# A change to a kernel

A Trainium2 kernel in Tile. Each change is traced through the code before it is run; then its result is given, and at the end why.

## The inputs

From the reference program:

~~~python
D_MODEL = 2048
BATCH = 1
SEQ = 512
DEPTH = 1
DEC_BATCH = 8
DEC_SEQ = 4
PAST_LEN = 2048
PAGE_SIZE = 128
HEAD_DIM = 64
D_CONV = D_MODEL // 2
N_HEADS = (D_MODEL // 2) // HEAD_DIM
D_ATTN = N_HEADS * HEAD_DIM
D_MIX = D_CONV + D_ATTN
CONV_A_WIDTH = 31
DIL_PATTERNS = ((128, 1), (512, 4), (2048, 16))
WIN_MAX = max(w for w, _ in DIL_PATTERNS)
ROPE_THETA = 10000.0
D_FF = 5632
FFN_CONV_WIDTH = 3
EPS = 1e-6
NEG_INF = -1e30
kernel_name = 'hymba_conformer_dilated_convffn_step'
_drawn_inputs = setup_inputs
def setup_inputs(seed: int = 0) -> dict:
    key = jax.random.key(seed)
    ks = jax.random.split(key, 26)
    def nrm(k, shape, s):
        return jax.random.normal(k, shape, jnp.float32) * s
    wb = min(WIN_MAX, PAST_LEN)
    L = DEPTH
    return {
        'x_prompt': nrm(ks[0], (BATCH, SEQ, D_MODEL), 1.0),
        'x_sample': nrm(ks[1], (DEC_BATCH, DEC_SEQ, D_MODEL), 1.0),
        'cache_win_k': nrm(ks[2], (L, DEC_BATCH, wb, N_HEADS, HEAD_DIM), 1.0),
        'cache_win_v': nrm(ks[3], (L, DEC_BATCH, wb, N_HEADS, HEAD_DIM), 1.0),
        'state_conv_a': nrm(ks[4], (L, DEC_BATCH, CONV_A_WIDTH - 1, D_CONV), 0.5),
        'state_ffn_conv': nrm(ks[5], (L, DEC_BATCH, FFN_CONV_WIDTH - 1, 2 * D_FF), 0.5),
        'c_prompt': nrm(ks[6], (BATCH, D_MODEL), 1.0),
        'c_sample': nrm(ks[7], (DEC_BATCH, D_MODEL), 1.0),
        'norm_mix_g': 1.0 + nrm(ks[8], (L, D_MODEL), 0.02),
        'norm_ffn_g': 1.0 + nrm(ks[9], (L, D_MODEL), 0.02),
        'w_ada': nrm(ks[10], (L, D_MODEL, 6 * D_MODEL), 0.5 * D_MODEL ** -0.5),
        'b_ada': nrm(ks[11], (L, 6 * D_MODEL), 0.02),
        'w_in': nrm(ks[12], (L, D_MODEL, 2 * D_CONV + 3 * D_ATTN), D_MODEL ** -0.5),
        'conv_a_w': nrm(ks[13], (L, CONV_A_WIDTH, D_CONV), CONV_A_WIDTH ** -0.5),
        'conv_a_b': nrm(ks[14], (L, D_CONV), 0.02),
        'ln_a_g': 1.0 + nrm(ks[15], (L, D_CONV), 0.02),
        'ln_a_b': nrm(ks[16], (L, D_CONV), 0.02),
        'q_norm_g': 1.0 + nrm(ks[17], (L, HEAD_DIM), 0.02),
        'k_norm_g': 1.0 + nrm(ks[18], (L, HEAD_DIM), 0.02),
        'w_out': nrm(ks[19], (L, D_MIX, D_MODEL), D_MIX ** -0.5),
        'w_up': nrm(ks[20], (L, D_MODEL, 2 * D_FF), D_MODEL ** -0.5),
        'ffn_conv_w': nrm(ks[21], (L, FFN_CONV_WIDTH, 2 * D_FF), FFN_CONV_WIDTH ** -0.5),
        'ffn_conv_b': nrm(ks[22], (L, 2 * D_FF), 0.02),
        'w_down': nrm(ks[23], (L, D_FF, D_MODEL), D_FF ** -0.5),
    }
def setup_inputs(seed=0):
    import zlib
    import numpy as np
    out = dict(_drawn_inputs(seed))
    spreads = {}
    factors = {'norm_mix_g': 2.77,
     'norm_ffn_g': 2.921,
     'conv_a_b': 8.0,
     'ln_a_g': 8.0,
     'ln_a_b': 8.0,
     'q_norm_g': 8.0,
     'k_norm_g': 2.839,
     'ffn_conv_b': 8.0}
    for name, (base, spread) in spreads.items():
        noise = np.random.default_rng([zlib.crc32(name.encode()), seed]).standard_normal(out[name].shape)
        drawn = base * np.exp(spread * noise) if base else spread * noise
        out[name] = __import__('jax').numpy.asarray(drawn.astype(out[name].dtype))
    for name, factor in factors.items():
        out[name] = (out[name] * factor).astype(out[name].dtype)
    return out
~~~

## The kernel

This version passes the check below.

~~~python
from collections import deque
from contextlib import ExitStack
from functools import partial
from itertools import chain
import numpy as np
import concourse.bass as bass
import concourse.tile as tile
from concourse import mybir
F32 = mybir.dt.float32
F32R = mybir.dt.float32r
AF = mybir.ActivationFunctionType
ALU = mybir.AluOpType
AX = mybir.AxisListType
PSUM = bass.MemoryType.PSUM
P = 128
D = 2048
KT = D // P
SEQ = 512
DB = 8
DT = 4
HALF = 272
HP = 256
HS = 16
N_HEADS = 16
HD = 64
NP = N_HEADS // 2
DC = 1024
CT = DC // P
W_CONV = 31
D_FF = 5632
FT = D_FF // P
UT = 2 * FT
PAST = 2048
EPS = 1e-6
NEG = -1e30
PATTERNS = ((128, 1), (512, 4), (2048, 16))
NOLD = 896
NKEY = NOLD + DB * DT
USEG = 2 + SEQ
UW = USEG + DB * (2 + DT)
UN = UW - 2
CHUNK = 4
NCHUNK = FT // CHUNK
RAW_W = 3
RAW_S = 4
W_BUFS = 5
T_BUFS = 4
RATE = 1.85
TAPS = 4
SIDE2 = 4
SIDE3 = 1.4
ADA_STAGES = ([(q, 4 + q) for q in range(4)] + [(8, 9), (10, 11)] +
              [(12 + q, 16 + q) for q in range(4)] + [(20, 21), (22, 23)])
D2D = (PAST - DT) * DC // 8
OFF_IDENT, OFF_ONES, OFF_BLK = 0, 128, 256
OFF_HMASK = 384
C_SMALL = 392
C_ROPE = 2 * 2 * HALF
C_PM = 4 * P
C_SM = NKEY
def sample_positions():
    pos = np.arange(PAST)
    keep = (pos >= PAST - 512) | (pos % 16 < DT)
    return pos[keep]
def log_mult(delta):
    m = np.zeros(delta.shape, np.int64)
    for window, dil in PATTERNS:
        m += (delta >= 0) & (delta <= window) & (delta % dil == 0)
    return np.where(m > 0, 8.0 * np.log(np.maximum(m, 1)), NEG).astype(np.float32)
def token_positions():
    s = np.tile(PAST + np.arange(DT), DB // 2)
    return np.concatenate([np.arange(256), s, np.arange(256, 512), s])
def constants():
    small = np.zeros((P, C_SMALL), np.float32)
    small[:, OFF_IDENT:OFF_IDENT + P] = np.eye(P)
    small[:, OFF_ONES:OFF_ONES + P] = 1.0
    small[:, OFF_BLK:OFF_BLK + P] = np.kron(np.eye(2), np.ones((HD, HD)))
    rows = np.arange(P)
    small[:, OFF_HMASK:OFF_HMASK + 8] = ((rows // DT) % 8)[:, None] == np.arange(8)[None, :]
    half = HD // 2
    inv = np.float32(10000.0) ** (-np.arange(half, dtype=np.float32) / np.float32(half))
    ang = inv.astype(np.float32)[:, None] * token_positions().astype(np.float32)[None, :]
    cos, sin = np.cos(ang).astype(np.float32), np.sin(ang).astype(np.float32)
    rope = np.concatenate([np.tile(cos, (4, 1)), np.tile(np.concatenate([-sin, sin]), (2, 1))], axis=1)
    q = np.arange(P)
    pm = np.concatenate([log_mult(128 * (3 - b) + q[:, None] - q[None, :]) for b in range(4)], axis=1)
    t = rows % DT
    old = log_mult(PAST + t[:, None] - sample_positions()[None, :])
    b = rows // 16
    kb, kt = np.arange(DB * DT) // DT, np.arange(DB * DT) % DT
    new = np.where(b[:, None] == kb[None, :], log_mult(t[:, None] - kt[None, :]), np.float32(NEG))
    sm = np.concatenate([old, new], axis=1)
    return small, rope.astype(np.float32), pm.astype(np.float32), sm.astype(np.float32)
def build(ctx, tc, A):
    nc = tc.nc
    def pool(name, bufs=1, space=None, side=None, to=ctx):
        kw = {"name": name, "bufs": bufs}
        if space is not None:
            kw["space"] = space
        if side is not None:
            kw["side"] = side
        return to.enter_context(tc.tile_pool(**kw))
    pers = pool("pers")
    wp = pool("wp")
    hlp = pool("hlp")
    halfp = pool("halfp", bufs=2)
    ps_main = pool("ps_main", bufs=2, space=PSUM)
    def f32(p, shape, name, **kw):
        return p.tile(shape, F32, name=name, **kw)
    def main_ps():
        return ps_main.tile([P, 2, 512], F32, name="acc")
    def halves(t):
        return t[:, :, 0:HALF]
    def pv(t):
        return t[:, :, 0:HP]
    def sv(t):
        return t[:, :, HP:HALF]
    def sv4(t):
        return t[:, :, HP:HALF].rearrange("p c (b t) -> p c b t", t=DT)
    def strided(view, dims):
        return bass.AP(view.tensor, view.offset, [list(view.ap[0])] + dims)
    def per_batch(ap):
        return ap.rearrange("p (c b o) -> p c b o", c=2, o=1).broadcast_to([P, 2, DB // 2, DT])
    small = f32(pers, [P, C_SMALL], "small")
    nc.scalar.dma_start(small, A["c_small"])
    ident = small[:, OFF_IDENT:OFF_IDENT + P]
    ones = small[:, OFF_ONES:OFF_ONES + P]
    blk = small[:, OFF_BLK:OFF_BLK + P]
    hmask = small[:, OFF_HMASK:OFF_HMASK + 8]
    cin = f32(pers, [P, KT, 9], "cin")
    nc.scalar.dma_start(cin, A["cT"])
    params = f32(pers, [P, 96 + 2 * KT + 2], "params")
    nc.scalar.dma_start(params, A["params"])
    b_ada = params[:, 0:96]
    g_mix = params[:, 96:96 + KT]
    g_ffn = params[:, 96 + KT:96 + 2 * KT]
    cw = f32(pers, [P, CT, W_CONV + 3], "cw")
    nc.scalar.dma_start(cw, A["conv_a"])
    qkg = f32(pers, [P, 4], "qkg")
    nc.scalar.dma_start(qkg, A["qk_g"])
    eps_t = f32(pers, [P, 1], "eps_t")
    nc.vector.memset(eps_t, EPS)
    modT = f32(pers, [P, 96, 9], "modT")
    SH1, SC1, G1, SH2, SC2, G2 = (16 * i for i in range(6))
    silc = cin
    silu_ins = nc.scalar.activation(silc, cin, AF.Silu).ins
    def raw_tile():
        return wp.tile([P, 1024], F32, name="raw_s", bufs=RAW_S)
    def load_w(src):
        raw = wp.tile([P, 1024], F32, name="raw_w", bufs=RAW_W)
        ins = nc.sync.dma_start(raw, src).ins
        return raw.rearrange("p (u a m) -> p u a m", u=2, m=P), ins
    def split_w(r3):
        hi = wp.tile([P, 4, P], F32R, name="whi", bufs=3)
        lo = wp.tile([P, 4, P], F32R, name="wlo", bufs=3)
        split(hi, lo, r3)
        return hi, lo
    def mm3(out, whi, wlo, xhi, xlo, start, stop):
        prods = ((whi, xhi), (whi, xlo), (wlo, xhi))
        for i, (w, x) in enumerate(prods):
            for c in range(2):
                nc.tensor.matmul(out[:, c, 0:HALF], lhsT=w, rhs=x[:, c, :],
                                 start=start and i == 0, stop=stop and i == 2)
    def mm_unit(out, src, xhi, xlo, k0, start, stop):
        raw, ins = load_w(src)
        for u in range(2):
            hi, lo = split_w(raw[:, u])
            for a in range(4):
                k = 4 * u + a
                mm3(out, hi[:, a, :], lo[:, a, :], xhi[:, k0 + k], xlo[:, k0 + k],
                    start and k == 0, stop and k == 7)
        return ins
    def mm_pair_unit(outs, src, xhi, xlo, k0, start, stop):
        raw, _ = load_w(src)
        for u in range(2):
            hi, lo = split_w(raw[:, u])
            for a in range(4):
                k = 2 * u + a // 2
                mm3(outs[a % 2], hi[:, a, :], lo[:, a, :], xhi[:, k0 + k], xlo[:, k0 + k],
                    start and k == 0, stop and k == 3)
    def run(*gens):
        for g in gens:
            for _ in g:
                pass
    background = deque()
    pend = [iter(())]
    def tick(n):
        for _ in range(min(n, len(background))):
            background.popleft()()
    def interleave(main, side, rate, bg):
        due = 0.0
        for n, _ in enumerate(main):
            tick(bg)
            if n % 2:
                next(pend[0], None)
            due += rate
            while due >= 1.0:
                due -= 1.0
                next(side, None)
    def ada_stage(psp, tmp, s):
        ps = psp.tile([P, 512], F32, name="x", bufs=1)
        for kt in range(KT):
            t = raw_tile()
            nc.sync.dma_start(t, A["w_ada"][s, kt])
            for j in range(4):
                nc.tensor.matmul(ps[32 * j:32 * j + 9, 0:256], lhsT=silc[:, kt, :],
                                 rhs=t[:, 256 * j:256 * j + 256], start=kt == 0, stop=kt == KT - 1)
            yield
        st = tmp.tile([P, 256], F32, name="ast", bufs=1)
        nc.gpsimd.memset(st, 0.0)
        for j in range(4):
            nc.scalar.copy(st[32 * j:32 * j + 9, 0:256], ps[32 * j:32 * j + 9, 0:256])
        pt = psp.tile([P, 512], F32, name="m")
        for q in range(2):
            nc.tensor.transpose(pt[:, q * P:(q + 1) * P], st[:, q * P:(q + 1) * P], ident)
        pt_v = pt[:, 0:256].rearrange("p (s j x) -> p j s x", s=2, x=32)
        for u in range(2):
            t0 = 4 * ADA_STAGES[s][u]
            nc.vector.tensor_tensor(
                modT[:, t0:t0 + 4, :].rearrange("p (j s) r -> p j s r", j=2),
                pt_v[:, 2 * u:2 * u + 2, :, 0:9],
                b_ada[:, t0:t0 + 4].rearrange("p (j s o) -> p j s o", j=2, o=1).broadcast_to([P, 2, 2, 9]),
                op=ALU.add)
    def scale_fold(base, gains, k0, n):
        m = modT[:, base + k0:base + k0 + n, :]
        nc.vector.scalar_tensor_tensor(
            m, m, 1.0, gains[:, k0:k0 + n].rearrange("p (k o) -> p k o", o=1).broadcast_to([P, n, 9]),
            op0=ALU.add, op1=ALU.mult)
    def wtile(tmp):
        return tmp.tile([P, 2, HALF], F32, name="w", bufs=W_BUFS)
    def newton(dst, r, v, tmp, add, mul):
        a = wtile(tmp)
        nc.vector.scalar_tensor_tensor(a, v, add, r, op0=ALU.add, op1=ALU.mult)
        nc.vector.scalar_tensor_tensor(a, a, mul, r, op0=ALU.mult, op1=ALU.mult)
        nc.vector.scalar_tensor_tensor(dst, a, 1.5, r, op0=ALU.add, op1=ALU.mult)
    def rstd_from(ps, n, tmp, dst):
        r = wtile(tmp)
        nc.scalar.activation(r, halves(ps), AF.Ln, bias=eps_t[:, 0:1], scale=1.0 / n)
        nc.scalar.activation(r, r, AF.Exp, scale=-0.5)
        newton(dst, r, halves(ps), tmp, n * EPS, -0.5 / n)
    def sumsq(acc, src, tmp, first):
        if first:
            nc.scalar.activation(acc, src, AF.Square)
        else:
            sq = wtile(tmp)
            nc.scalar.activation(sq, src, AF.Square)
            nc.vector.tensor_tensor(acc, acc, sq, op=ALU.add)
    def ones_sum(ps, w, src, start=True, stop=True):
        for c in range(2):
            nc.tensor.matmul(ps[:, c, 0:HALF], lhsT=w, rhs=src[:, c, :], start=start, stop=stop)
    def modulated(xk, rstd, sc, sh, hi, lo, tmp):
        xn = wtile(tmp)
        nc.vector.tensor_tensor(xn, xk, rstd, op=ALU.mult)
        nc.scalar.activation(pv(xn), pv(xn), AF.Identity, bias=modT[:, sh, 0:1], scale=modT[:, sc, 0:1])
        nc.vector.tensor_tensor(sv4(xn), sv4(xn), per_batch(modT[:, sc, 1:9]), op=ALU.mult)
        nc.vector.tensor_tensor(sv4(xn), sv4(xn), per_batch(modT[:, sh, 1:9]), op=ALU.add)
        nc.scalar.copy(hi, xn)
        nc.vector.tensor_tensor(lo, xn, hi.bitcast(F32), op=ALU.subtract)
    def gated_add(dst, ps, gate, tmp):
        nc.vector.scalar_tensor_tensor(pv(dst), pv(ps), modT[:, gate, 0:1], pv(dst),
                                       op0=ALU.mult, op1=ALU.add)
        t = tmp.tile([P, 2, HS], F32, name="tg")
        nc.vector.tensor_tensor(t.rearrange("p c (b t) -> p c b t", t=DT), sv4(ps),
                                per_batch(modT[:, gate, 1:9]), op=ALU.mult)
        nc.vector.tensor_tensor(sv(dst), sv(dst), t, op=ALU.add)
    def split(hi, lo, src):
        nc.scalar.copy(hi, src)
        nc.vector.tensor_tensor(lo, src, hi.bitcast(F32), op=ALU.subtract)
    def hl_tiles():
        return (hlp.tile([P, KT, 2, HALF], F32R, name="hhi"), hlp.tile([P, KT, 2, HALF], F32R, name="hlo"))
    def half_tile():
        return halfp.tile([P, 8, 2, HALF], F32, name="half")
    mid = ctx.enter_context(ExitStack())
    psm = pool("psm", bufs=3, space=PSUM, to=mid)
    with tc.issue_after(silu_ins):
        nc.scalar.preload_act_table_set("natural_log_exp_and_others")
    b1 = mid.enter_context(ExitStack())
    wk = pool("wk", bufs=4, to=b1)
    w_in = A["w_in"]
    rope = f32(wk, [P, 2, 2, HALF], "rope", bufs=1)
    pm = f32(wk, [P, C_PM], "pm", bufs=1)
    mixO = mixA = None
    qs = f32(pers, [P, NP, 2, HS], "qs")
    kn = f32(pers, [P, NP, 2, HS], "kn")
    vn = f32(pers, [P, NP, 2, HS], "vn")
    r1 = mid.enter_context(ExitStack())
    part = f32(pool("partp", to=r1, side="right"), [P, 6, 2, HALF], "part")
    def qkr_tile():
        return wk.tile([P, 2, HALF], F32, name="qkr", bufs=4)
    xh = [half_tile(), half_tile()]
    for i in range(4):
        nc.sync.dma_start(xh[i // 2][:, 4 * (i % 2):4 * (i % 2) + 4], A["xT"][:, 4 * i:4 * i + 4])
    ssum = qkr_tile()
    for k in range(KT):
        sumsq(ssum, xh[k // 8][:, k % 8], wk, k == 0)
    rstd1 = qkr_tile()
    ps = main_ps()
    ones_sum(ps, ones, ssum)
    rstd_from(ps, D, wk, rstd1)
    hhi, hlo = hl_tiles()
    nc.scalar.dma_start(rope, A["c_rope"])
    nc.scalar.dma_start(pm, A["c_pm"])
    for s in range(4):
        run(ada_stage(psm, wk, s))
        scale_fold(SC1, g_mix, 4 * s, 4)
        for k in range(4 * s, 4 * s + 4):
            modulated(xh[k // 8][:, k % 8], rstd1, SC1 + k, SH1 + k, hhi[:, k], hlo[:, k], wk)
        for i in range(3):
            pss = [main_ps(), main_ps()]
            mm_pair_unit(pss, A["w_in0"][i, s], hhi, hlo, 4 * s, True, True)
            for j in range(2):
                dst = part[:, 2 * i + j]
                if s == 0:
                    nc.scalar.copy(dst, halves(pss[j]))
                else:
                    nc.vector.tensor_tensor(dst, halves(pss[j]), dst, op=ALU.add)
    mixO = half_tile()
    def qk_tile(src, n, dst_new, hp):
        sq = wtile(wk)
        nc.scalar.activation(sq, src, AF.Square)
        qg = wtile(wk)
        for s in range(4):
            a, b = 32 * s, 32 * (s ^ 1)
            nc.scalar.copy(qg[a:a + 32], src[b:b + 32])
        r = wtile(wk)
        ss = []
        for c in range(2):
            s_ps = psm.tile([P, 512], F32, name="m")
            nc.tensor.matmul(s_ps[:, 0:HALF], lhsT=blk, rhs=sq[:, c, :], start=True, stop=True)
            nc.scalar.activation(r[:, c], s_ps[:, 0:HALF], AF.Ln, bias=eps_t[:, 0:1], scale=1.0 / HD)
            ss.append(s_ps)
        nc.scalar.activation(r, r, AF.Exp, scale=-0.5)
        for c in range(2):
            nc.vector.scalar_tensor_tensor(sq[:, c], ss[c][:, 0:HALF], HD * EPS, r[:, c], op0=ALU.add, op1=ALU.mult)
        out = qkr_tile()
        nc.vector.scalar_tensor_tensor(out, src, qkg[:, n:n + 1], rope[:, 0], op0=ALU.mult, op1=ALU.mult)
        nc.vector.scalar_tensor_tensor(qg, qg, qkg[:, 2 + n:3 + n], rope[:, 1], op0=ALU.mult, op1=ALU.mult)
        nc.vector.scalar_tensor_tensor(sq, sq, -0.5 / HD, r, op0=ALU.mult, op1=ALU.mult)
        nc.vector.scalar_tensor_tensor(r, sq, 1.5, r, op0=ALU.add, op1=ALU.mult)
        nc.vector.tensor_tensor(out, out, qg, op=ALU.add)
        nc.vector.tensor_tensor(out, out, r, op=ALU.mult)
        nc.gpsimd.tensor_copy(dst_new[:, hp], sv(out))
        return out
    def attn_prompt(hp, qr, kr, vt):
        for qi in range(4):
            n = P * (qi + 1)
            pts = []
            for par in range(2):
                rows = slice(HD * par, HD * par + HD)
                s_ps = psm.tile([P, 512], F32, name="m")
                lq = qr[rows, qi // 2, P * (qi % 2):P * (qi % 2) + P]
                if qi == 3:
                    nc.tensor.matmul(s_ps, lhsT=lq, rhs=kr[rows, :, 0:HP], start=True, stop=True)
                else:
                    n0 = min(n, HP)
                    nc.tensor.matmul(s_ps[:, 0:n0], lhsT=lq, rhs=kr[rows, 0, 0:n0], start=True, stop=True)
                    if qi == 2:
                        nc.tensor.matmul(s_ps[:, HP:n], lhsT=lq, rhs=kr[rows, 1, 0:P], start=True, stop=True)
                p = wk.tile([P, 512], F32, name="t2k", bufs=T_BUFS)
                st = wk.tile([P, 3], F32, name="st", bufs=8)
                nc.vector.tensor_tensor_reduce(p[:, 0:n], s_ps[:, 0:n], pm[:, 512 - n:512], scale=1.0,
                                               scalar=-3.0e38, op0=ALU.add, op1=ALU.max, accum_out=st[:, 0:1])
                nc.vector.tensor_scalar(st[:, 1:2], st[:, 0:1], -0.125, None, op0=ALU.mult)
                nc.scalar.activation(p[:, 0:n], p[:, 0:n], AF.Exp, bias=st[:, 1:2], scale=0.125, accum_out=st[:, 2:3])
                nc.vector.reciprocal(st[:, 0:1], st[:, 2:3])
                nc.vector.tensor_scalar(p[:, 0:n], p[:, 0:n], st[:, 0:1], None, op0=ALU.mult)
                t_ps = psm.tile([P, 512], F32, name="m")
                for kj in range(qi + 1):
                    nc.tensor.transpose(t_ps[:, P * kj:P * kj + P], p[:, P * kj:P * kj + P], ident)
                pt = wk.tile([P, 512], F32, name="t2k", bufs=T_BUFS)
                nc.scalar.copy(pt[:, 0:n], t_ps[:, 0:n])
                pts.append(pt)
            o_ps = psm.tile([P, 512], F32, name="m")
            for kj in range(qi + 1):
                for par in range(2):
                    rows = slice(HD * par, HD * par + HD)
                    nc.tensor.matmul(o_ps[rows, 0:P], lhsT=vt[:, kj, rows],
                                     rhs=pts[par][:, P * kj:P * kj + P], start=kj == 0, stop=kj == qi,
                                     skip_group_check=True)
            nc.scalar.copy(mixO[:, hp, qi // 2, P * (qi % 2):P * (qi % 2) + P], o_ps[:, 0:P])
            yield
    def project(t):
        if t < 6:
            return part[:, t]
        ps = main_ps()
        mm_unit(ps, w_in[t, 0], hhi, hlo, 0, True, False)
        yield
        mm_unit(ps, w_in[t, 1], hhi, hlo, 8, False, True)
        src = wtile(wk)
        nc.scalar.copy(src, halves(ps))
        yield
        return src
    def qkv(hp):
        src = yield from project(3 * hp)
        qr = qk_tile(src, 0, qs, hp)
        src = yield from project(3 * hp + 1)
        kr = qk_tile(src, 1, kn, hp)
        nc.scalar.dma_start(A["o_k_p"][hp], pv(kr))
        vT = yield from project(3 * hp + 2)
        nc.scalar.dma_start(A["o_v_p"][hp], pv(vT))
        nc.gpsimd.tensor_copy(vn[:, hp], sv(vT))
        run(pend[0])
        vt = wk.tile([P, 4, P], F32, name="vt", bufs=1)
        t_ps = psm.tile([P, 512], F32, name="m")
        for kj in range(4):
            nc.tensor.transpose(t_ps[:, P * kj:P * kj + P],
                                vT[:, kj // 2, P * (kj % 2):P * (kj % 2) + P], ident)
        nc.scalar.copy(vt.rearrange("p a b -> p (a b)"), t_ps)
        pend[0] = attn_prompt(hp, qr, kr, vt)
        yield
    def finish_attention():
        yield from pend[0]
    def ada_rest(stages, psp, tmp):
        for s in stages:
            yield from ada_stage(psp, tmp, s)
    def gate_tile(ps_g):
        sig = wtile(wk)
        sig_ins = nc.scalar.activation(sig, halves(ps_g), AF.Sigmoid).ins
        with tc.issue_after(sig_ins):
            nc.scalar.preload_act_table_set("natural_log_exp_and_others")
        return sig
    def conv_tile(i, ps_v, sig):
        g_p = r2p.tile([P, 30 + SEQ], F32, name="g_p", bufs=2)
        g_s = r2p.tile([P, DB, 30 + DT], F32, name="g_s", bufs=2)
        nc.gpsimd.memset(g_p[:, 0:30], 0.0)
        nc.scalar.dma_start(g_s, A["state_a"][i])
        nc.vector.tensor_tensor(g_p[:, 30:].rearrange("p (c n) -> p c n", c=2), pv(ps_v), pv(sig), op=ALU.mult)
        nc.vector.tensor_tensor(g_s.rearrange("p (c b) w -> p c b w", c=2)[:, :, :, 30:],
                                sv4(ps_v), sv4(sig), op=ALU.mult)
        acc = mixA[:, i]
        pa = pv(acc)
        def win(j):
            return g_p[:, j:j + SEQ].rearrange("p (c n) -> p c n", c=2)
        def tap(j):
            nc.vector.scalar_tensor_tensor(pa, win(j), cw[:, i, j:j + 1], pa, op0=ALU.mult, op1=ALU.add)
        def sample(c):
            pr = wk.tile([P, 4, DT, W_CONV + 1], F32, name="t2k", bufs=T_BUFS)
            win_s = strided(g_s[:, 4 * c:4 * c + 4, :], [[30 + DT, 4], [1, DT], [1, W_CONV]])
            taps = cw[:, i, 0:W_CONV].rearrange("p (a o j) -> p a o j", a=1, o=1).broadcast_to([P, 4, DT, W_CONV])
            nc.vector.tensor_tensor(pr[:, :, :, 0:W_CONV], win_s, taps, op=ALU.mult)
            nc.vector.tensor_reduce(sv4(acc)[:, c], pr[:, :, :, 0:W_CONV], axis=AX.X, op=ALU.add)
            if c:
                nc.vector.tensor_scalar(sv(acc), sv(acc), cw[:, i, W_CONV:W_CONV + 1], None, op0=ALU.add)
                nc.scalar.dma_start(A["o_ca_s"][i], g_s)
        nc.scalar.activation(pa, win(0), AF.Identity, bias=cw[:, i, W_CONV:W_CONV + 1], scale=cw[:, i, 0:1])
        nc.scalar.dma_start(A["o_ca_p"][i], g_p[:, SEQ:])
        background.extend(partial(sample, c) for c in range(2))
        background.extend(partial(tap, j) for j in range(1, W_CONV))
    def conv_group(i):
        sig = None
        for t in (1, 0):
            ps = main_ps()
            for h in range(2):
                mm_unit(ps, w_in[24 + 2 * i + t, h], hhi, hlo, 8 * h, h == 0, h == 1)
                if h and t:
                    sig = gate_tile(ps)
                elif h:
                    conv_tile(i, ps, sig)
                yield
    hk = NOLD // 2
    def attn_sample(j):
        vnew = r2p.tile([DB * DT, 2, 256], F32, name="vnew")
        t_ps = psm.tile([P, 512], F32, name="m")
        for n in range(2):
            nc.tensor.transpose(t_ps[0:32, P * n:P * n + P], vn[:, 2 * j + n].rearrange("p c n -> p (c n)"), ident)
        for n in range(2):
            nc.scalar.copy(vnew[:, n], t_ps[0:32, 0:256])
        qb = r2p.tile([P, DB, 2, 32], F32, name="qb")
        nc.gpsimd.memset(qb, 0.0)
        for n in range(2):
            for par in range(2):
                rows = slice(HD * par, HD * par + HD)
                for o in range(2):
                    col = 16 * o + (2 * n + par) * DT
                    nc.gpsimd.tensor_copy(qb.rearrange("p (b o) n x -> p b o n x", o=2)[rows, :, o, n, col:col + DT],
                                          qs[rows, 2 * j + n].rearrange("p c (b o t) -> p (c b) o t", o=2, t=DT)[:, :, o])
        p = r2p.tile([P, NKEY], F32, name="p")
        st = wk.tile([P, 6], F32, name="sst", bufs=2)
        for h in range(2):
            w = hk + 32 * h
            s_ps = psm.tile([P, 512], F32, name="x", bufs=1)
            for o in range(2):
                for n in range(2):
                    ks = []
                    for u in range(2):
                        t = raw_tile()
                        nc.sync.dma_start(t[:, 0:2 * hk], A["kT_c"][j, h, o, n, u])
                        ks += [t[:, 0:hk], t[:, hk:2 * hk]]
                    for g in range(4):
                        nc.tensor.matmul(s_ps[32 * g:32 * g + 32, 0:hk], lhsT=qb[:, 2 * g + o, n, :],
                                         rhs=ks[g], start=o == 0 and n == 0, stop=o == 1 and n == 1,
                                         skip_group_check=True)
                    if h:
                        for g in range(4):
                            nc.tensor.matmul(s_ps[32 * g:32 * g + 32, hk:w], lhsT=qb[:, 2 * g + o, n, :],
                                             rhs=kn[:, 2 * j + n].rearrange("p c n -> p (c n)"),
                                             start=False, stop=o == 1 and n == 1, skip_group_check=True)
                yield
            nc.vector.tensor_tensor_reduce(p[:, h * hk:h * hk + w], s_ps[:, 0:w], smk[:, h * hk:h * hk + w], scale=1.0,
                                           scalar=st[:, 0:1] if h else -3.0e38, op0=ALU.add, op1=ALU.max,
                                           accum_out=st[:, 2 * h:2 * h + 1])
        nc.vector.tensor_scalar(st[:, 3:4], st[:, 2:3], -0.125, None, op0=ALU.mult)
        nc.scalar.activation(p, p, AF.Exp, bias=st[:, 3:4], scale=0.125, accum_out=st[:, 4:5])
        nc.vector.reciprocal(st[:, 5:6], st[:, 4:5])
        nc.vector.tensor_scalar(p, p, st[:, 5:6], None, op0=ALU.mult)
        yield
        o_ps = psm.tile([P, 512], F32, name="x", bufs=1)
        for kt in range(8):
            w = P if kt < 7 else 32
            if kt % 4 == 0:
                t_ps = psm.tile([P, 512], F32, name="m")
                for q in range(4):
                    wq = P if kt + q < 7 else 32
                    nc.tensor.transpose(t_ps[0:wq, P * q:P * q + P], p[:, P * (kt + q):P * (kt + q) + wq], ident)
                pT = wk.tile([P, 512], F32, name="t2k", bufs=T_BUFS)
                if kt == 0:
                    nc.scalar.copy(pT, t_ps)
                else:
                    nc.scalar.copy(pT[:, 0:384], t_ps[:, 0:384])
                    nc.scalar.copy(pT[0:32, 384:512], t_ps[0:32, 384:512])
            rhs = []
            for u in range(2):
                if kt < 7:
                    t = raw_tile()
                    nc.sync.dma_start(t, A["v_c"][j, kt, u])
                    rhs += [t[:, 0:512], t[:, 512:1024]]
                else:
                    rhs += [vnew.rearrange("p a b -> p (a b)")] * 2
            for g in range(4):
                c0 = P * (kt % 4) + 32 * g
                nc.tensor.matmul(o_ps[32 * g:32 * g + 32, :], lhsT=pT[0:w, c0:c0 + 32], rhs=rhs[g],
                                 start=kt == 0, stop=kt == 7)
            yield
        om = wk.tile([P, 8, HD], F32, name="t2k", bufs=T_BUFS)
        nc.vector.tensor_tensor(om, o_ps.rearrange("p (h d) -> p h d", d=HD),
                                hmask.rearrange("p (h o) -> p h o", o=1).broadcast_to([P, 8, HD]), op=ALU.mult)
        od = wk.tile([P, HD], F32, name="t2k", bufs=T_BUFS)
        nc.vector.tensor_reduce(od, om.rearrange("p h d -> p d h"), axis=AX.X, op=ALU.add)
        t_ps = psm.tile([P, 512], F32, name="m")
        nc.tensor.transpose(t_ps[0:HD, 0:P], od, ident)
        src = t_ps[0:HD, 0:P].rearrange("p (c b n r t) -> p c b n r t", c=2, n=2, r=2, t=DT)
        for n in range(2):
            for par in range(2):
                nc.scalar.copy(sv4(mixO[HD * par:HD * par + HD, 2 * j + n]), src[:, :, :, n, par, :])
        yield
    run(qkv(0), qkv(1))
    r1.close()
    mixA = half_tile()
    r2 = mid.enter_context(ExitStack())
    r2p = pool("r2", to=r2, side="right")
    smk = f32(r2p, [P, C_SM], "smk")
    nc.scalar.dma_start(smk, A["c_sm"])
    side = chain(ada_rest(range(4, 6), psm, wk), attn_sample(0), ada_rest(range(6, 8), psm, wk), attn_sample(1),
                 ada_rest(range(8, 10), psm, wk), attn_sample(2))
    seq = [("a", 0), ("h", 2), ("a", 1), ("h", 3), ("a", 2), ("h", 4), ("a", 3), ("h", 5), ("a", 4), ("h", 6),
           ("a", 5), ("a", 6), ("a", 7), ("h", 7)]
    interleave(chain.from_iterable(conv_group(i) if k == "a" else qkv(i) for k, i in seq), side, RATE, TAPS)
    run(side)
    tick(len(background))
    ps = main_ps()
    for i in range(CT):
        ones_sum(ps, ones, mixA[:, i], start=i == 0, stop=i == CT - 1)
    mean = wtile(wk)
    nc.scalar.activation(mean, halves(ps), AF.Copy, scale=-1.0 / DC)
    ps = main_ps()
    for i in range(CT):
        nc.vector.tensor_tensor(mixA[:, i], mixA[:, i], mean, op=ALU.add)
        sq = wtile(wk)
        nc.scalar.activation(sq, mixA[:, i], AF.Square)
        ones_sum(ps, ones, sq, start=i == 0, stop=i == CT - 1)
    rstd = wtile(wk)
    rstd_from(ps, DC, wk, rstd)
    mhi, mlo = hl_tiles()
    for i in range(CT):
        nc.vector.tensor_tensor(mixA[:, i], mixA[:, i], rstd, op=ALU.mult)
        silu_ins = nc.scalar.activation(mixA[:, i], mixA[:, i], AF.Silu, bias=cw[:, i, W_CONV + 2:W_CONV + 3],
                                        scale=cw[:, i, W_CONV + 1:W_CONV + 2]).ins
        split(mhi[:, i], mlo[:, i], mixA[:, i])
    with tc.issue_after(silu_ins):
        nc.scalar.preload_act_table_set("natural_log_exp_and_others")
    x2 = [half_tile()]
    nc.scalar.dma_start(x2[0], A["xT"][:, 0:8])
    def gated(m, ps, tmp):
        gated_add(x2[m // 8][:, m % 8], ps, G1 + m, tmp)
    def first_pair(h, tmp):
        pss = [main_ps(), main_ps()]
        for q in range(2):
            mm_pair_unit(pss, A["w_out0"][2 * h + q], mhi, mlo, 8 * h + 4 * q, q == 0, q == 1)
            yield
        for j in range(2):
            gated(j, pss[j], tmp)
    def conv_half():
        yield from first_pair(0, wk)
        for m in range(2, 8):
            ps = main_ps()
            mm_unit(ps, A["w_out"][m, 0], mhi, mlo, 0, True, True)
            gated(m, ps, wk)
            yield
    side = chain(finish_attention(), attn_sample(3))
    interleave(conv_half(), side, SIDE2, 0)
    run(side)
    scale_fold(SC2, g_ffn, 0, KT)
    nc.scalar.dma_start(A["o_k_n"], kn)
    nc.scalar.dma_start(A["o_v_n"], vn)
    for i in range(CT):
        split(mhi[:, 8 + i], mlo[:, 8 + i], mixO[:, i])
    r2.close()
    b1.close()
    o1 = mid.enter_context(ExitStack())
    op = pool("op", bufs=4, to=o1)
    x2.append(half_tile())
    nc.scalar.dma_start(x2[1], A["xT"][:, 8:16])
    ssum2 = op.tile([P, 2, HALF], F32, name="ssum", bufs=1)
    def rest():
        yield from first_pair(1, op)
        for m in range(2):
            sumsq(ssum2, x2[0][:, m], op, m == 0)
        for m in range(2, KT):
            ps = main_ps()
            for h in range(1 if m < 8 else 0, 2):
                mm_unit(ps, A["w_out"][m, h], mhi, mlo, 8 * h, h == 0 or m < 8, h == 1)
                yield
            gated(m, ps, op)
            sumsq(ssum2, x2[m // 8][:, m % 8], op, False)
    side = ada_rest(range(10, 12), psm, op)
    interleave(rest(), side, SIDE3, 0)
    run(side)
    rstd2 = op.tile([P, 2, HALF], F32, name="rstd", bufs=1)
    ps = main_ps()
    ones_sum(ps, ones, ssum2)
    rstd_from(ps, D, op, rstd2)
    h2hi, h2lo = hl_tiles()
    for k in range(KT):
        modulated(x2[k // 8][:, k % 8], rstd2, SC2 + k, SH2 + k, h2hi[:, k], h2lo[:, k], op)
    mid.close()
    fs = ctx.enter_context(ExitStack())
    psf = pool("psf", bufs=2, space=PSUM, to=fs)
    fp = pool("fp", bufs=1, to=fs)
    fw = f32(fp, [P, UT, 4], "fw")
    nc.scalar.dma_start(fw, A["ffn_conv"])
    copies = [(n, b, i) for n in "kv" for b in range(DB) for i in range(8)]
    turn = [0]
    def ffn_ps():
        turn[0] += 1
        if turn[0] % 2:
            return main_ps()
        return psf.tile([P, 2, 512], F32, name="acc2")
    def shift_cache(ins, n=1):
        for _ in range(n):
            if copies:
                name, b, i = copies.pop(0)
                with tc.issue_after(ins):
                    nc.sync.dma_start(
                        A[f"o_{name}_s"][b, i * D2D:(i + 1) * D2D].rearrange("(p f) -> p f", p=P),
                        A[f"cache_{name}"][b, DT * DC + i * D2D:DT * DC + (i + 1) * D2D].rearrange("(p f) -> p f", p=P))
    def up_conv(m, st_in, tails, slot, ps=None):
        if ps is None:
            ps = ffn_ps()
            for h in range(2):
                ins = mm_unit(ps, A["w_up"][m, h], h2hi, h2lo, 8 * h, h == 0, h == 1)
                if h:
                    shift_cache(ins)
        us = fp.tile([P, UW], F32, name="us", bufs=2)
        seg = us[:, USEG:].rearrange("p (b w) -> p b w", w=2 + DT)
        nc.gpsimd.memset(us[:, 0:2], 0.0)
        nc.gpsimd.tensor_copy(seg[:, :, 0:2], st_in[:, slot])
        nc.scalar.copy(us[:, 2:USEG].rearrange("p (c n) -> p c n", c=2), pv(ps))
        nc.scalar.copy(us[:, USEG:].rearrange("p (c b w) -> p c b w", c=2, w=2 + DT)[:, :, :, 2:], sv4(ps))
        nc.gpsimd.tensor_copy(tails[:, slot, 0, :], us[:, SEQ:SEQ + 2])
        nc.gpsimd.tensor_copy(tails[:, slot, 1:9, :], seg[:, :, DT:DT + 2])
        acc = fp.tile([P, UN], F32, name="ca", bufs=2)
        nc.scalar.activation(acc, us[:, 0:UN], AF.Identity, bias=fw[:, m, 3:4], scale=fw[:, m, 0:1])
        for j in (1, 2):
            nc.vector.scalar_tensor_tensor(acc, us[:, j:j + UN], fw[:, m, j:j + 1], acc, op0=ALU.mult, op1=ALU.add)
        return acc
    acts = {}
    def up_pair(f, st_in, tails, j):
        pss = (None, None)
        if f == 0:
            pss = (ffn_ps(), ffn_ps())
            for q in range(4):
                mm_pair_unit(pss, A["w_up0"][q], h2hi, h2lo, 4 * q, q == 0, q == 3)
        gt = up_conv(f, st_in, tails, 2 * j, pss[0])
        vl = up_conv(FT + f, st_in, tails, 2 * j + 1, pss[1])
        nc.scalar.activation(gt, gt, AF.Silu)
        a = fp.tile([P, 2, HALF], F32, name="a", bufs=1)
        nc.vector.tensor_tensor(pv(a), gt[:, 0:SEQ].rearrange("p (c n) -> p c n", c=2),
                                vl[:, 0:SEQ].rearrange("p (c n) -> p c n", c=2), op=ALU.mult)
        def smp(t):
            return strided(t[:, USEG:UN], [[24, 2], [6, 4], [1, DT]])
        nc.vector.tensor_tensor(sv4(a), smp(gt), smp(vl), op=ALU.mult)
        hi = fp.tile([P, 2, HALF], F32R, name="ahi", bufs=6)
        lo = fp.tile([P, 2, HALF], F32R, name="alo", bufs=6)
        split(hi, lo, a)
        acts[f] = (hi, lo)
    def down(c, last):
        for mp in range(8):
            raw, ins = load_w(A["w_down"][c, mp])
            if mp % 2:
                shift_cache(ins)
            for j in range(2):
                m = 2 * mp + j
                hi, lo = split_w(raw[:, j])
                ps = ffn_ps()
                for k in range(CHUNK):
                    ahi, alo = acts[CHUNK * c + k]
                    mm3(ps, hi[:, k, :], lo[:, k, :], ahi, alo, k == 0, k == CHUNK - 1)
                xm = x2[m // 8][:, m % 8]
                gated_add(xm, ps, G2 + m, fp)
                if last:
                    nc.scalar.dma_start(A["o_y"][m], xm)
    for c in range(NCHUNK):
        st_in = fp.tile([P, 2 * CHUNK, DB, 2], F32, name="st_in", bufs=2)
        nc.scalar.dma_start(st_in, A["state_f"][c])
        tails = fp.tile([P, 2 * CHUNK, 9, 2], F32, name="tails", bufs=2)
        for j in range(CHUNK):
            up_pair(CHUNK * c + j, st_in, tails, j)
            if c and j == 1:
                down(c - 1, False)
        nc.scalar.dma_start(A["o_fc"][c], tails)
    down(NCHUNK - 1, True)
    assert not copies
def tok(xp, xs):
    s = xs.reshape(DB * DT, -1)
    return np.concatenate([xp[0:256], s[0:16], xp[256:512], s[16:32]], axis=0)
def untok(y):
    p = np.concatenate([y[0:256], y[272:528]], axis=0)
    s = np.concatenate([y[256:272], y[528:544]], axis=0)
    return p, s
def chan(a, n):
    return np.asarray(a).reshape(n, P).T
def kernel(**inputs):
    import concourse.bacc as _bacc
    from concourse.bass_utils import run_bass_kernel_spmd as _run
    I = {k: np.asarray(v) for k, v in inputs.items()}
    small, rope, pm, sm = constants()
    def units(w, tiles):
        a = w.reshape(2, 8, P, -1, P)
        a = a.transpose(3, 0, 2, 1, 4)
        return np.ascontiguousarray(a[tiles].reshape(len(tiles), 2, P, 8 * P))
    xT = np.ascontiguousarray(tok(I["x_prompt"][0], I["x_sample"]).T.reshape(KT, P, 2, HALF).transpose(1, 0, 2, 3))
    c9 = np.concatenate([I["c_prompt"], I["c_sample"]], axis=0)
    cT = np.ascontiguousarray(c9.T.reshape(KT, P, 9).transpose(1, 0, 2))
    params = np.concatenate([chan(I["b_ada"][0], 96), chan(I["norm_mix_g"][0], KT), chan(I["norm_ffn_g"][0], KT),
                             np.zeros((P, 2), np.float32)], axis=1)
    conv_a = np.concatenate([I["conv_a_w"][0], I["conv_a_b"], I["ln_a_g"], I["ln_a_b"]], axis=0)
    conv_a = np.ascontiguousarray(conv_a.T.reshape(CT, P, W_CONV + 3).transpose(1, 0, 2))
    ffn_conv = np.concatenate([I["ffn_conv_w"][0], I["ffn_conv_b"]], axis=0)
    ffn_conv = np.ascontiguousarray(ffn_conv.T.reshape(UT, P, 4).transpose(1, 0, 2))
    qk_g = np.stack([np.tile(np.roll(g, s), 2) for s in (0, HD // 2) for g in (I["q_norm_g"][0], I["k_norm_g"][0])],
                    axis=1)
    def pair_units(w, pairs):
        a = w.reshape(4, 4, P, -1, P)[:, :, :, pairs]
        return np.ascontiguousarray(a.transpose(3, 0, 2, 1, 4, 5).reshape(len(pairs), 4, P, 8 * P))
    a_tiles = [t for i in range(CT) for t in (i, CT + i)]
    qkv_tiles = [16 + 8 * n + hp for hp in range(NP) for n in range(3)]
    w_in = units(I["w_in"][0], np.array(qkv_tiles + a_tiles))
    w_in0 = pair_units(I["w_in"][0], np.array(qkv_tiles[:6]).reshape(3, 2))
    w_out0 = pair_units(I["w_out"][0], np.array([[0, 1]]))[0]
    w_up0 = pair_units(I["w_up"][0], np.array([[0, FT]]))[0]
    w_ada = I["w_ada"][0].reshape(KT, P, 24, 512)[:, :, np.array(ADA_STAGES)]
    w_ada = np.ascontiguousarray(w_ada.transpose(2, 0, 1, 3, 4).reshape(len(ADA_STAGES), KT, P, 1024))
    w_out = units(I["w_out"][0], np.arange(16))
    w_up = units(I["w_up"][0], np.arange(UT))
    w_down = I["w_down"][0].reshape(NCHUNK, CHUNK, P, 8, 2, P).transpose(0, 3, 2, 4, 1, 5)
    w_down = np.ascontiguousarray(w_down.reshape(NCHUNK, 8, P, 8 * P))
    sa = I["state_conv_a"][0].transpose(2, 0, 1).reshape(CT, P, DB, 30)
    state_a = np.zeros((CT, P, DB, 30 + DT), np.float32)
    state_a[..., 0:30] = sa
    sf = I["state_ffn_conv"][0].transpose(2, 0, 1).reshape(2, NCHUNK, CHUNK, P, DB, 2)
    state_f = np.ascontiguousarray(sf.transpose(1, 3, 2, 0, 4, 5).reshape(NCHUNK, P, 2 * CHUNK, DB, 2))
    pos = sample_positions()
    kc, vc = I["cache_win_k"][0], I["cache_win_v"][0]
    kT_c = kc[:, pos].transpose(0, 2, 3, 1).reshape(DB, 4, 2, P, 2, NOLD // 2)
    kT_c = kT_c.reshape(2, 2, 2, 4, 2, P, 2, NOLD // 2)
    kT_c = np.ascontiguousarray(kT_c.transpose(3, 6, 2, 4, 0, 5, 1, 7).reshape(4, 2, 2, 2, 2, P, NOLD))
    v_c = vc[:, pos].reshape(2, 4, 7, P, 4, 256)
    v_c = np.ascontiguousarray(v_c.transpose(4, 2, 0, 3, 1, 5).reshape(4, 7, 2, P, 4 * 256))
    arrays = {
        "c_small": small, "c_rope": rope.reshape(P, 2, 2, HALF), "c_pm": pm, "c_sm": sm,
        "xT": xT, "cT": cT, "params": params, "conv_a": conv_a, "ffn_conv": ffn_conv, "qk_g": qk_g,
        "w_ada": w_ada, "w_in": w_in, "w_in0": w_in0, "w_out0": w_out0, "w_up0": w_up0, "w_out": w_out, "w_up": w_up, "w_down": w_down,
        "state_a": state_a, "state_f": state_f, "kT_c": kT_c, "v_c": v_c,
        "cache_k": kc.reshape(DB, PAST * DC), "cache_v": vc.reshape(DB, PAST * DC),
    }
    arrays = {k: np.ascontiguousarray(v) for k, v in arrays.items()}
    outs = {
        "o_y": (KT, P, 2, HALF), "o_k_p": (NP, P, 2, HP), "o_v_p": (NP, P, 2, HP),
        "o_k_n": (P, NP, 2, HS), "o_v_n": (P, NP, 2, HS),
        "o_ca_p": (CT, P, 30), "o_ca_s": (CT, P, DB, 30 + DT),
        "o_fc": (NCHUNK, P, 2 * CHUNK, 9, 2),
        "o_k_s": (DB, (PAST - DT) * DC), "o_v_s": (DB, (PAST - DT) * DC),
    }
    nc = _bacc.Bacc("TRN2", target_bir_lowering=False, num_devices=1)
    aps = {k: nc.dram_tensor(k, a.shape, mybir.dt.from_np(a.dtype), kind="ExternalInput").ap()
           for k, a in arrays.items()}
    for k, s in outs.items():
        aps[k] = nc.dram_tensor(k, s, F32, kind="ExternalOutput").ap()
    with tile.TileContext(nc, schedule_with_timeline_sim=True) as tc, ExitStack() as ctx:
        build(ctx, tc, aps)
    r = _run(nc, [arrays], core_ids=[0]).results[0]
    R = {k: np.asarray(r[k]) for k in outs}
    yp, ys = untok(R["o_y"].reshape(D, 2 * HALF).T)
    def heads(a):
        return np.ascontiguousarray(a.reshape(DC, SEQ).T.reshape(1, 1, SEQ, N_HEADS, HD))
    def new_rows(a):
        return a.reshape(2, HD, NP, DB, DT).transpose(3, 4, 2, 0, 1).reshape(DB, DT, N_HEADS, HD)
    def window(old, new):
        return np.concatenate([old.reshape(DB, PAST - DT, N_HEADS, HD), new_rows(new)], axis=1)[None]
    fc = R["o_fc"].reshape(NCHUNK, P, CHUNK, 2, 9, 2).transpose(4, 5, 3, 0, 2, 1).reshape(9, 2, 2 * D_FF)
    return (
        np.ascontiguousarray(yp)[None], np.ascontiguousarray(ys).reshape(DB, DT, D),
        heads(R["o_k_p"]), heads(R["o_v_p"]),
        np.ascontiguousarray(R["o_ca_p"].reshape(DC, 30).T)[None, None],
        np.ascontiguousarray(fc[0])[None, None],
        window(R["o_k_s"], R["o_k_n"]), window(R["o_v_s"], R["o_v_n"]),
        np.ascontiguousarray(R["o_ca_s"].reshape(DC, DB, 30 + DT)[:, :, DT:].transpose(1, 2, 0))[None],
        np.ascontiguousarray(fc[1:9])[None],
    )
~~~

## The check

Each version is built for the chip and then run in the instruction-level simulator with its race detector on. The run must end, and the outputs must be finite and agree with the reference within bounds. A version can fail by a data race, a semaphore race, a deadlock, NaN or inf, wrong values, a read of memory that it has not written, or a refusal by the build. The simulator fills memory that was never written with NaN and refuses most reads of bytes that still belong to an earlier tile. Tile gives a tile its slot at its first write; tiles of one tag take their slots in the order in which the code first writes them, while other ready work may be reordered; a deadlock over slots is found when the kernel is built.

## Change 1, to the kernel above

~~~diff
--- before.py
+++ after.py
@@ -45,9 +45,11 @@
 RAW_S = 4
 W_BUFS = 5
 T_BUFS = 4
-RATE = 1.85
+RATE = 2
 TAPS = 4
+TAPS_END = 6
 SIDE2 = 4
+PLAN = "a0 h2 a1 h3 a2 h4 a3 h5 a4 h6 a5 a6 a7"
 SIDE3 = 1.4
 ADA_STAGES = ([(q, 4 + q) for q in range(4)] + [(8, 9), (10, 11)] +
               [(12 + q, 16 + q) for q in range(4)] + [(20, 21), (22, 23)])
@@ -184,6 +186,7 @@
                 pass
     background = deque()
     pend = [iter(())]
+    heads = set()
     def tick(n):
         for _ in range(min(n, len(background))):
             background.popleft()()
@@ -407,6 +410,7 @@
                                 vT[:, kj // 2, P * (kj % 2):P * (kj % 2) + P], ident)
         nc.scalar.copy(vt.rearrange("p a b -> p (a b)"), t_ps)
         pend[0] = attn_prompt(hp, qr, kr, vt)
+        heads.add(hp)
         yield
     def finish_attention():
         yield from pend[0]
@@ -459,6 +463,8 @@
                 yield
     hk = NOLD // 2
     def attn_sample(j):
+        while not {2 * j, 2 * j + 1} <= heads and j < 3:
+            yield
         vnew = r2p.tile([DB * DT, 2, 256], F32, name="vnew")
         t_ps = psm.tile([P, 512], F32, name="m")
         for n in range(2):
@@ -552,10 +558,16 @@
     nc.scalar.dma_start(smk, A["c_sm"])
     side = chain(ada_rest(range(4, 6), psm, wk), attn_sample(0), ada_rest(range(6, 8), psm, wk), attn_sample(1),
                  ada_rest(range(8, 10), psm, wk), attn_sample(2))
-    seq = [("a", 0), ("h", 2), ("a", 1), ("h", 3), ("a", 2), ("h", 4), ("a", 3), ("h", 5), ("a", 4), ("h", 6),
-           ("a", 5), ("a", 6), ("a", 7), ("h", 7)]
-    interleave(chain.from_iterable(conv_group(i) if k == "a" else qkv(i) for k, i in seq), side, RATE, TAPS)
+    interleave(chain.from_iterable(conv_group(int(k[1])) if k[0] == "a" else qkv(int(k[1])) for k in PLAN.split()),
+               side, RATE, TAPS)
     run(side)
+    side = attn_sample(3)
+    for n, _ in enumerate(qkv(7)):
+        tick(TAPS_END)
+        next(pend[0], None)
+        if n > 3:
+            for _ in range(4):
+                next(side)
     tick(len(background))
     ps = main_ps()
     for i in range(CT):
@@ -596,7 +608,7 @@
             mm_unit(ps, A["w_out"][m, 0], mhi, mlo, 0, True, True)
             gated(m, ps, wk)
             yield
-    side = chain(finish_attention(), attn_sample(3))
+    side = chain(finish_attention(), side)
     interleave(conv_half(), side, SIDE2, 0)
     run(side)
     scale_fold(SC2, g_ffn, 0, KT)
~~~

### Trace

**Step 1. The hunks.**
- Constants: `RATE` becomes 2, and `TAPS_END = 6` and `PLAN` are new. These drive trace order only.
- `heads = set()` in `build`: a Python set.
- `qkv`: `heads.add(hp)` comes before its last yield.
- `attn_sample`: a waiting loop precedes the first allocation. It gates the reads of `vn`, `qs` and `kn` for `2 * j` and `2 * j + 1`.
- Main interleave: the sequence comes from `PLAN`, and `("h", 7)` leaves it. A new loop over `qkv(7)` ticks the background, advances `pend[0]`, and calls `next(side)` on `attn_sample(3)`. It touches PSUM tags `m` and `x`, wk tags `t2k` and `sst`, r2p tags `vnew`, `qb` and `p`, and `raw_s`.
- Later side: `chain(finish_attention(), side)` takes the already started generator.

**Step 2. PLAN against the old list.**
The string gives a0 h2 a1 h3 a2 h4 a3 h5 a4 h6 a5 a6 a7, which is the old order without h7. `int(k[1])` reads one digit and every index is one digit. Every convolution tile is still enqueued once. `heads` inside `build` is a local set, while the `heads` function lives in `kernel`, so the names do not meet.

**Step 3. Can the waiting loop spin for ever?**
The condition is `while not {2 * j, 2 * j + 1} <= heads and j < 3`. Python parses it as (not subset) and (j < 3).
- j = 0 needs heads 0 and 1, which `run(qkv(0), qkv(1))` added.
- j = 1 needs 2 and 3.
- j = 2 needs 4 and 5. Head 5 comes from h5 in `PLAN`, before `run(side)`.

By the time `run(side)` drains the chain, heads 0 to 6 are in the set, so each loop ends. For j = 3 the second term is false at once, so this generator never waits, whatever the set holds. Its safety rests on where the new loop calls it.

**Step 4. Yields of `qkv(7)`.**
`project(t)` with t = 21, 22 and 23 is not below 6. Each emits `mm_unit`, a yield, `mm_unit`, the copy to `src`, and a second yield. `mm_unit` is a plain function. The body therefore runs as follows:
- n = 0: first half of the q matmuls.
- n = 1: second half of q and its copy.
- n = 2: `qk_tile(src, 0, qs, 7)` writes `qs[:, 7]`, then the first half of k.
- n = 3: second half of k.
- n = 4: `qk_tile(src, 1, kn, 7)` writes `kn[:, 7]`, the `o_k_p` DMA is issued, then the first half of v.
- n = 5: second half of v and the copy to `src`.
- n = 6: `nc.gpsimd.tensor_copy(vn[:, hp], sv(vT))`, the rest of `pend[0]`, the vt transposes, the new `pend[0]`, and `heads.add(7)`.

**Step 5. First trips of `attn_sample(3)`.**
The guard `if n > 3` is first true at n = 4, and the body then calls `next(side)` four times. Are all three sources of head 7 traced by then?
- `qs[:, 7]`: written at n = 2, so yes.
- `kn[:, 7]`: written at n = 4, before the loop body runs, so yes.
- `vn[:, 7]`: its only writer is the tensor_copy of n = 6.

The first `next(side)` passes the waiting loop without a yield, since `j < 3` is false. It then emits
`nc.tensor.transpose(t_ps[0:32, P * n:P * n + P], vn[:, 2 * j + n].rearrange("p c n -> p (c n)"), ident)`
for n = 0 and n = 1, which reads `vn[:, 6]` and `vn[:, 7]`. Head 6 was written by h6. Head 7's 32 columns have no writer traced so far.

**Step 6. Could anything else have filled `vn[:, 7]`?**
`vn = f32(pers, [P, NP, 2, HS], "vn")` is a pers tile with one buffer and its own name, opened at the start and kept open throughout. There is no memset of it. The other uses are the write at `vn[:, hp]`, this transpose, and the final `o_v_n` DMA. Calls for hp = 0 to 6 touch slices 0 to 6 only. Slice 7 is therefore bytes the kernel has never written.

Might reordering repair it? Dependencies follow from the access history in trace order. The tensor_copy on GpSimd comes after the transpose, so it becomes a write after a read and must wait for the transpose. The missing value cannot arrive first, and this holds on every schedule.

**Step 7. Where the bytes go.**
The transpose puts head 7's 32 token rows into `t_ps[0:32, 128:256]`. `nc.scalar.copy(vnew[:, n], t_ps[0:32, 0:256])` keeps both heads. At kt = 7, `vnew` is the rhs of the `o_ps` matmuls. The `hmask` product multiplies by 0 or 1, and 0 times NaN stays NaN. The reduction then mixes the columns, and `mixO[:, 6]` and `mixO[:, 7]` sample columns feed w_out and `o_y`. The damage would reach outputs, but the unwritten read comes before it.

**Step 8. Remaining places: exhaustion and slots.**
`attn_sample(3)` yields 2 per h for two values of h, then 1, 8 and 1, which is 14. The new loop takes 4 each at n = 4, 5 and 6, or 12. So `next(side)` without a default does not raise StopIteration, and the last 2 fall to the later chain.

PSUM tag `x` has one buffer. The earlier `run(side)` finished ada stages 4 to 9 and samples 0 to 2, and stages 10 and 11 start only after this generator is drained. No second user interleaves with it.

Tag `t2k` has four buffers. `pT` is used before its yield. `p` and `pts` in `attn_prompt` are consumed before its yield. `pr` lives inside one `sample`. No cycle arises from these.

**Step 9. Pools and taps.**
`smk`, `qb`, `p` and `vnew` live in r2p, which closes after the later `run(side)`. `tick(TAPS_END)` pops at most what is queued, and `tick(len(background))` still drains the rest before the layer norm reads `mixA`. `next(pend[0], None)` on head 6's prompt attention is followed by `run(pend[0])` at n = 6, before `vt` is rewritten. Head 7's own generator is finished by `finish_attention`. Those parts close.

**Step 10. Weighing.**
One fault stands and it does not depend on timing: the transpose of `vn[:, 7]` is traced at n = 4, two trips before the only write of that slice. Tile orders the later write behind it, so there is no data race. The simulator's NaN fill makes a NaN report the alternative label. The forecast is a failure by a read of memory that was never written.

Verdict before the run: it reads memory that it has not written, or goes out of bounds (chance of passing: 3 in 100).

### Result

The version produced NaN or inf.

~~~text
NonfiniteError: m_8502 has 4096 nan elements, 50%
~~~

## Trying a fix

Step 5 found it. Likely `m_8502` is the copy into `vnew[:, n]`: 32 × 256 is 8192 elements, and head 7's 32 × 128 is the 4096 reported, 50%. Dropping `and j < 3` makes the existing wait cover `vn[:, 7]` too.

~~~diff
--- before.py
+++ after.py
@@ -464,5 +464,5 @@
     hk = NOLD // 2
     def attn_sample(j):
-        while not {2 * j, 2 * j + 1} <= heads and j < 3:
+        while not {2 * j, 2 * j + 1} <= heads:
             yield
         vnew = r2p.tile([DB * DT, 2, 256], F32, name="vnew")
~~~

Heads 6 and 7 are both in the set only at n = 6, after the copy into `vn[:, 7]`. The eight calls at n = 4 and 5 then only wait; four real advances follow and ten stay for the later chain, so nothing runs out. The pause falls in the second score tile of tag `x`, which has no other user then, and no `pT` is alive. A hidden slot or ordering fault remains a small risk. Chance of passing: 92 in 100.

The patched version passed the check.

The pass confirms that the full guard makes `attn_sample(3)` wait until `vn[:, 7]` is written. This cures the fault, though it gives up overlap: four advances fall inside the `qkv(7)` loop, not 12. Against "`m_8502` is the copy", `m` names `t_ps`, which the copy reads. Moving the `vnew` block to kt = 7, its first use, is an untested alternative. The patched version was not run on a chip.

## Why change 1 failed

The deciding rule, that a value must be written earlier in code order than its read, comes from the code and Tile's dependency tracking. In the first kernel the lines were safe because `attn_sample(3)` ran only after `("h", 7)` was complete.

A chip would be harmed too: the code makes it use whatever bytes lie in that slice as head 7's new values, giving wrong sample outputs (not run).

The trace in hindsight. The forecast was right in cause: steps 4 to 6 decided it. The result came under step 10's alternative label, as NaN.

Step 8 is false in "`pT` is used before its yield". `pT` is made at kt = 0 and kt = 4 and read by the matmuls of kt 0 to 3 and 4 to 7, across three yields each time. Its closing of tag `t2k` therefore lacked that case. The failing version made both `pT` tiles inside the new loop and still built without a deadlock. The patched version makes them only in the later chain, so its pass does not test that overlap. The count of 14 yields, 12 of them used before the patch, recounts correctly.

To carry over. When a generator is started earlier inside another's loop, list for each trip what the producer has emitted and check every slice that the consumer's calls up to that trip read, above all where a readiness guard exempts that index.
